# A change to a kernel

A Trainium2 kernel in Tile. Each change is traced through the code before it is run; then its result is given, and at the end why.

## The inputs

From the reference program:

~~~python
D_MODEL = 1024
BATCH = 1
SEQ = 512
DEPTH = 1
N_HEADS = 8
N_KV_HEADS = 2
HEAD_DIM = 64
GQA_GROUP = N_HEADS // N_KV_HEADS
ATTN_DIM = N_HEADS * HEAD_DIM
KV_DIM = N_KV_HEADS * HEAD_DIM
WINDOW = 128
ATTN_BLOCK = 128
ROT_DIM = HEAD_DIM // 4
ROPE_THETA = 500000.0
CONV_DIM = D_MODEL // 2
CONV_WIDTH = 3
SPLIT_SIZES = (ATTN_DIM, KV_DIM, KV_DIM, CONV_DIM, CONV_DIM, CONV_DIM, D_MODEL, D_MODEL)
PROJ_WIDTH = sum(SPLIT_SIZES)
SPLIT_POINTS = tuple(int(v) for v in np.cumsum(SPLIT_SIZES)[:-1])
N_GROUPS = 4
EXPERTS_PER_GROUP = 8
N_EXPERTS = N_GROUPS * EXPERTS_PER_GROUP
TOP_K = 2
D_FF_EXPERT = D_MODEL // 4
MOE_BLOCK = 128
NORM_EPS = 1e-6
MASK_VALUE = -1e30
DEPTH_2 = 2
GRID_W = 64
Q_BLOCK = 128
ROPE_THETA_2 = 10000.0
EPS = 1e-6
A_HEADS = 8
A_KV_HEADS = 2
B_HEADS = 8
B_Q_RANK = 384
B_KV_RANK = 256
B_NOPE = 64
B_ROPE = 32
B_V = 64
C_HEADS = 16
C_WIN_ROWS = 8
C_WIN_COLS = 16
D_FF = 4 * D_MODEL
A_Q = A_HEADS * HEAD_DIM
A_KV = A_KV_HEADS * HEAD_DIM
def setup_inputs(seed=0):
    out = dict(first_inputs(seed))
    for name, value in second_inputs(seed + 1).items():
        if name != "x":
            out[name + "_2"] = value
    return out
def setup_inputs(seed=0):
    import zlib
    import numpy as np
    out = dict(_drawn_inputs(seed))
    spreads = {}
    factors = {'q_norm_g': 7.567,
     'k_norm_g': 8.0,
     'attn_sink': 8.0,
     'b_router_group': 7.907,
     'b_router_expert': 5.142,
     'norm_mix_2': 4.155,
     'ev_a_q_norm_2': 8.0,
     'ev_a_k_norm_2': 8.0,
     'ev_b_q_norm_2': 8.0,
     'ev_b_kv_norm_2': 8.0,
     'od_rpb_2': 7.115}
    for name, (base, spread) in spreads.items():
        noise = np.random.default_rng([zlib.crc32(name.encode()), seed]).standard_normal(out[name].shape)
        drawn = base * np.exp(spread * noise) if base else spread * noise
        out[name] = __import__('jax').numpy.asarray(drawn.astype(out[name].dtype))
    for name, factor in factors.items():
        out[name] = (out[name] * factor).astype(out[name].dtype)
    return out
~~~

## The kernel

This version passes the check below. Parts that the changes do not touch are left out, as marked.

~~~python
from contextlib import ExitStack
import numpy as np
import concourse.bass as bass
import concourse.tile as tile
from concourse import mybir
F32 = mybir.dt.float32
F32R = mybir.dt.float32r
BF = mybir.dt.bfloat16
I32 = mybir.dt.int32
AF = mybir.ActivationFunctionType
OP = mybir.AluOpType
AX = mybir.AxisListType
T = 512
# ... lines 14 to 20 left out
class Core:
    def __init__(self, ctx, tc, aps):
# ... lines 23 to 25 left out
        self.slab = ctx.enter_context(tc.tile_pool(name="slab", bufs=1))
        self.wp = ctx.enter_context(tc.tile_pool(name="wp", bufs=1))
        self.tmp = ctx.enter_context(tc.tile_pool(name="tmp", bufs=1))
        self.ps = ctx.enter_context(tc.tile_pool(name="ps", bufs=1, space=bass.MemoryType.PSUM))
        self.dram = ctx.enter_context(tc.tile_pool(name="dr", bufs=1, space=bass.MemoryType.DRAM))
        self.jobs = []
        self.groups = []
        self.n_dma = 0
        raw = lambda: self.wp.tile([128, 2048], F32, name="raw", tag="raw", bufs=NRAW)
# ... lines 35 to 39 left out
        self.side = []
        self.due = []
        self.ratio = 1.0
        self.raw = {}
        self.spl = {}
    def add_job(self, ap, blocks, split=True, ring=0):
        j = len(self.jobs)
        self.jobs.append((ap, ring))
        gs, off = [], 0
        for w, n in blocks:
            if not split:
                gs.append((off, w * n, w))
                off += w * n
                continue
            while n:
                k = min(n, SPL // w)
                gs.append((off, w * k, w))
                off += w * k
                n -= k
        gs = [(j, o, n, w, split, i == len(gs) - 1) for i, (o, n, w) in enumerate(gs)]
        return gs
    def _dma(self):
        while self.n_dma < len(self.jobs):
# ... lines 63 to 77 left out
    def _split(self, upto):
        nc = self.nc
        while self.n_split < len(self.groups) and self.n_split <= upto:
            j, off, n, w, split, last = self.groups[self.n_split]
            if not split or j not in self.raw:
# ... lines 83 to 86 left out
            nc.scalar.copy(h[:, :n], r)
# ... lines 88 to 92 left out
    def blk_w(self, ahead=NSPL - 1):
        g = self.cur
        j, off, n, w, split, last = self.groups[g]
# ... lines 96 to 105 left out
    def take_raw(self):
        j = self.groups[self.cur][0]
# ... lines 108 to 118 left out
    def mark(self, label):
        pass
    def pool(self, es, name, side="left"):
        return es.enter_context(self.tc.tile_pool(name=name, bufs=1, side=side, reuse_waits="tile"))
    def bank(self, tag="acc"):
        bufs = {"acc": 2, "S": 3, "T": 2, "O": 1}[tag]
        return self.ps.tile([128, 512], F32, name="ps" + tag, tag=tag, bufs=bufs)
    def t512(self, dt=F32, tag="t", bufs=7, pool=None):
        return (pool or self.tmp).tile([128, 512], dt, name=tag, tag=tag, bufs=bufs)
    def run(self, main):
        n = 0.0
        for _ in main:
            self.tick()
            n += self.ratio
            while n >= 1:
                n -= 1
                self.step()
        self.mark("rest")
        while self.side or self.due:
            self.tick()
            self.step()
    def later(self, n, f):
        self.due.append([n, f])
    def tick(self):
        for e in list(self.due):
# ... lines 144 to 147 left out
    def step(self):
        if self.side:
            try:
                next(self.side[0])
            except StopIteration:
                self.side.pop(0)
    def mm3(self, acc, wh, wl, xh, xl, first, last):
        nc = self.nc
        nc.tensor.matmul(acc, wh, xh, start=first, stop=False)
        nc.tensor.matmul(acc, wh, xl, start=False, stop=False)
        nc.tensor.matmul(acc, wl, xh, start=False, stop=last)
    def block(self, nk, xh, xl, acc, first=True, last=True, x0=0):
        for k in range(nk):
# ... lines 161 to 163 left out
            yield
    def split(self, src, h, l, scale=None):
        nc = self.nc
        if scale is None:
            nc.scalar.copy(h, src)
            nc.vector.tensor_sub(l, src, h)
        else:
            nc.scalar.activation(h, src, AF.Copy, scale=scale)
            nc.vector.scalar_tensor_tensor(l, src, scale, h, op0=OP.mult, op1=OP.subtract)
# ... lines 173 to 190 left out
    def norm_tokens(self, s, n=D):
        t = self.bank("T")
        self.token_sums(s, self.ones[:, 0:1], 1, t, 0)
# ... lines 194 to 198 left out
    def rows(self, cols, t, p0=0, p1=128):
        for i in range(4):
            self.nc.tensor.matmul(t[p0:p1, i * 128:i * 128 + 128], cols[:, i:i + 1].to_broadcast([128, p1 - p0]),
                                  self.ident, start=True, stop=True)
    def row_tile(self, cols):
        out = self.tmp.tile([128, T], F32, name="rstd", tag="rstd", bufs=1)
        t = self.bank("T")
        self.rows(cols, t)
        self.nc.scalar.copy(out, t)
        return out
    def norm_begin(self, g0):
        H = self.slab.tile([128, NB, T], F32R, name="xh", tag="H")
        L = self.slab.tile([128, NB, T], F32R, name="xl", tag="L")
        s = self.tmp.tile([128, T], F32, name="ss", tag="ss", bufs=1)
        def done(d, xd):
            self.split(xd, H[:, d], L[:, d], self.gains[:, g0 + d:g0 + d + 1])
            self.square(s, xd, d)
        return H, L, s, done
    def square(self, s, x, d):
        if d == 0:
            self.nc.scalar.activation(s, x, AF.Square)
        else:
            q = self.t512()
            self.nc.scalar.activation(q, x, AF.Square)
            self.nc.gpsimd.tensor_add(s, s, q)
# ... lines 224 to 226 left out
def setup(c):
# ... lines 228 to 232 left out
    c.ident, c.ones, c.blk = cst[:, 0:128], cst[:, 128:256], cst[:, 256:384]
FC = 4
def ffn_jobs(c, name):
    w = c.a[name]
    for j in range(w.shape[0]):
        c.groups += c.add_job(w[j], [(128, 16)])
def ffn(c, X, H, L, s, finish):
    nc = c.nc
    c.mark("ffn")
    with c.tc.tile_pool(name="ffn", bufs=1, reuse_waits="tile") as pool:
        us = {}
        st = {}
        def evac(acc, uh, ul):
            r = c.t512()
            r2 = c.t512()
            u = c.t512()
# ... lines 249 to 251 left out
            c.split(u, uh, ul)
# ... lines 253 to 257 left out
        def rows():
            st["r2"] = c.row_tile(st["q"])
        def up(ch):
# ... lines 261 to 263 left out
            for f in range(FC):
                acc = c.bank()
                yield from c.block(8, H, L, acc)
                if ch == 0 and f == 0:
                    stats()
                    c.later(4, rows)
                    c.later(4, lambda acc=acc: evac(acc, uh[:, 0], ul[:, 0]))
                else:
                    evac(acc, uh[:, f], ul[:, f])
        def down(ch):
            uh, ul = us.pop(ch)
            for d in range(NB):
                acc = c.bank()
                yield from c.block(FC, uh, ul, acc)
# ... lines 278 to 280 left out
        def main():
            yield from up(0)
            for ch in range(8):
                if ch < 7:
                    yield from up(ch + 1)
                yield from down(ch)
        c.ratio = 1.0
        c.run(main())
def final_norm(c, X, s, out):
    nc = c.nc
    c.mark("final")
    rstd = c.row_tile(c.norm_tokens(s))
    g0 = GAINS["final"]
    for d in range(NB):
        y = c.t512()
        if d % 2 == 0:
            nc.vector.scalar_tensor_tensor(y, X[:, d], c.gains[:, g0 + d:g0 + d + 1], rstd, op0=OP.mult, op1=OP.mult)
        else:
            z = c.t512()
            nc.scalar.activation(z, X[:, d], AF.Copy, scale=c.gains[:, g0 + d:g0 + d + 1])
            nc.gpsimd.tensor_mul(y, z, rstd)
        nc.sync.dma_start(out[:, d], y)
def blocks(w, mb, kb):
    return w.reshape(kb, 128, mb, 128)
def feat(v):
    return np.ascontiguousarray(v.reshape(-1, 128).T)
def lay_ffn(up, down):
    u = blocks(up, 32, 8).transpose(2, 1, 0, 3).reshape(32, 128, 1024)
# ... lines 309 to 311 left out
    for ch in range(8):
        a = u[ch * 4:ch * 4 + 4].reshape(2, 2, 128, 1024).transpose(0, 2, 1, 3).reshape(2, 128, 2048)
        b = dn[ch * 4:ch * 4 + 4].transpose(2, 1, 0, 3).reshape(2, 4, 128, 512).transpose(0, 2, 1, 3).reshape(2, 128, 2048)
        order.append((a, b))
    jobs.append(order[0][0])
    for ch in range(8):
        if ch < 7:
            jobs.append(order[ch + 1][0])
        jobs.append(order[ch][1])
    return np.concatenate(jobs)
class Heads:
    def __init__(self, c, n, cos, sin, mask):
        self.c, self.n, self.cos, self.sin, self.mask = c, n, cos, sin, mask
        self.bank = c.bank("O")
    def take(self, acc, g, b, write):
        c, nc = self.c, self.c.nc
        z = c.t512(tag="z", bufs=4, pool=c.at)
        q = c.t512()
        nc.scalar.activation(z, acc, AF.Copy, scale=g)
        nc.scalar.activation(q, acc, AF.Square)
        def sums():
            c.token_sums(q, c.blk[:, 0:128:64], 2, self.bank, 8 * b)
        def turn():
            t1 = c.t512()
            t2 = c.t512()
            nc.vector.stream_shuffle(t2, z, self.mask)
            nc.gpsimd.tensor_mul(t1, z, self.cos)
            nc.gpsimd.tensor_mul(t2, t2, self.sin)
            c.later(5, lambda: add(t1, t2))
        def add(t1, t2):
            nc.vector.tensor_add(z, t2, t1)
            write(z)
        c.later(2, sums)
        c.later(2, turn)
    def scales(self, rcol):
        c, nc = self.c, self.c.nc
        n = 2 * self.n
        r2 = c.few((4,))
        nc.vector.tensor_mul(r2, rcol, rcol)
        a = c.few((4, n))
        nc.vector.tensor_mul(a.rearrange("p i (b h) -> p b i h", h=2),
                             self.bank[:, :4 * n].rearrange("p (b i h) -> p b i h", i=4, h=2),
                             r2[:, None, :, None].to_broadcast([128, self.n, 4, 2]))
        nc.vector.tensor_scalar(a, a, 1.0 / 64, EPS, op0=OP.mult, op1=OP.add)
        y = c.rsqrt(a, (4, n))
# ... lines 357 to 368 stand in the diff
    nc.scalar.copy(vz, acc)
    def turn():
        t = c.bank("T")
        for i in range(4):
            nc.tensor.transpose(t[:, i * 128:i * 128 + 128], vz[:, i * 128:i * 128 + 128], c.ident)
        nc.vector.tensor_mul(V, t.rearrange("p (i f) -> p i f", f=128), rcol[:, :, None].to_broadcast([128, 4, 128]))
    c.later(2, turn)
def write_q(c, r, qst):
    nc = c.nc
    nc.scalar.copy(qst[0:64, 0], r[0:64])
    nc.scalar.copy(qst[64:128, 1], r[64:128])
    nc.vector.tensor_sub(qst[64:128, 0], r[0:64], qst[0:64, 0])
    nc.vector.tensor_sub(qst[0:64, 1], r[64:128], qst[64:128, 1])
def write_k(c, r, kst):
    nc = c.nc
    for h in range(2):
        s = slice(64 * h, 64 * h + 64)
        o = slice(64 - 64 * h, 128 - 64 * h)
        nc.scalar.copy(kst[s, h, 0], r[s])
        nc.scalar.copy(kst[o, h, 0], r[s])
        nc.vector.tensor_sub(kst[s, h, 1], r[s], kst[s, h, 0])
        nc.vector.tensor_sub(kst[o, h, 1], r[s], kst[s, h, 0])
def pairs_attn(c, units, scores, scale, pv, sink=None, lag=2, ready=None):
    nc = c.nc
    steps = [(u, hh, i) for u in units for hh in range(2) for i in range(4)]
    st = {}
    fin = []
    def s_step(n):
        u, hh, i = steps[n]
        if hh == 0 and i == 0:
            st[u] = dict(nm=c.at.tile([128, 4, 2], F32, name="nm", tag="nm", bufs=3),
                         sm=c.at.tile([128, 4, 2], F32, name="sm", tag="sm", bufs=3), p={})
        d = st[u]
        nm = d["nm"][:, i, hh:hh + 1]
        p = c.at.tile([128, c.pw], F32, name="p", tag="p", bufs=c.pbufs)
        src, w = scores(u, hh, i, nm, p)
        nc.scalar.activation(p[:, :w], src, AF.Exp, bias=nm, scale=scale(u, hh, i), accum_out=d["sm"][:, i, hh:hh + 1])
        d["p"][hh, i] = p
    def t_step(n):
        u, hh, i = steps[n]
# ... lines 409 to 414 left out
        for m, kb in enumerate(kbs):
            nc.tensor.transpose(t[:, m * 128:m * 128 + 128], p[:, m * 128:m * 128 + 128], c.ident)
        src = t[:, :128 * len(kbs)].rearrange("p (a b) -> p a b", b=128)
        if n % 2:
            nc.scalar.copy(pv.dst(d["pt"], hh, i), src)
        else:
            nc.vector.tensor_copy(pv.dst(d["pt"], hh, i), src)
        if hh == 1 and i == 3:
            fin.append((n, u))
    def f_step(u):
# ... lines 425 to 433 left out
        yield
        o = c.bank("O")
        yield from pv.run(u, d["pt"], o)
        t = c.bank("T")
        for hh in range(2):
            c.rows(rs[:, :, hh], t, 64 * hh, 64 * hh + 64)
        rb = c.t512()
        nc.scalar.copy(rb, t)
        yield
        pv.out(u, o, rb)
        yield
    c.started = 0
    for n in range(len(steps) + lag):
        if n < len(steps):
            while ready is not None and not ready(steps[n][0]):
                yield
# ... lines 450 to 452 left out
            yield
        if n >= lag:
            t_step(n - lag)
            yield
        if fin and (n - lag > fin[0][0] or n == len(steps) + lag - 1):
            yield from f_step(fin.pop(0)[1])
    while fin:
        yield from f_step(fin.pop(0)[1])
def w_jobs(c, moe):
    a = c.a
    for j in range(9):
        c.groups += c.add_job(a["w_in_a"][j], [(128, 16)])
    for j in range(8):
        c.groups += c.add_job(a["w_gccp"][j], [(128, 12)])
    for j in range(4):
        c.groups += c.add_job(a["w_in_g"][j], [(128, 16)])
    for j in range(2):
        c.groups += c.add_job(a["w_ap"][j], [(128, 16)])
    next(moe)
    for j in range(4):
        c.groups += c.add_job(a["w_out"][j], [(128, 16)])
WSWAP = list(range(8, 16)) + list(range(8)) + list(range(16, 32))
class WindowPV:
    def __init__(self, c, V, vcol, oh, ol, bufs):
        self.c, self.V, self.vcol, self.oh, self.ol, self.bufs = c, V, vcol, oh, ol, bufs
# ... lines 478 to 480 left out
        return self.c.at.tile([128, 2, 12, 128], F32, name="pt", tag="pt", bufs=self.bufs)
# ... lines 482 to 484 left out
    def run(self, u, pt, o):
        nc = self.c.nc
        for kb in range(4):
            q = self.kbs(kb)
            for hh in range(2):
                v = self.vcol(u, hh)
                nc.tensor.matmul(o[64 * hh:64 * hh + 64, q[0] * 128:q[-1] * 128 + 128],
                                 self.V[:, kb, v:v + 64],
                                 pt[:, hh, 3 * kb + q[0] - kb + 1:3 * kb + q[-1] - kb + 2, :],
                                 start=kb == 0, stop=kb == 3, skip_group_check=True)
            yield
    def out(self, u, o, rb):
        t = self.c.t512()
        self.c.nc.vector.tensor_mul(t, o, rb)
        self.c.split(t, self.oh[:, u], self.ol[:, u])
class FullPV(WindowPV):
    def kbs(self, i):
        return range(4)
    def alloc(self, u):
        return self.c.slab.tile([128, 2, 4, T], F32, name="pt", tag="X")
    def dst(self, pt, hh, i):
        return pt[:, hh, :, i * 128:i * 128 + 128]
    def run(self, u, pt, o):
        for kb in range(4):
            for hh in range(2):
                v = self.vcol(u, hh)
                self.c.nc.tensor.matmul(o[64 * hh:64 * hh + 64], self.V[:, kb, v:v + 64], pt[:, hh, kb],
                                        start=kb == 0, stop=kb == 3, skip_group_check=True)
            yield
def window(c):
    nc, a = c.nc, c.a
    G = c.gains
    c.mark("win")
# ... lines 518 to 540 left out
    kst = pool.tile([128, 2, 2, T], F32R, name="kst")
    V = pool.tile([128, 4, 128], F32, name="V")
    nsink = pool.tile([128, 8], F32, name="nsink")
    nc.vector.tensor_scalar(nsink, G[:, GAINS["sink"]:GAINS["sink"] + 8], -1.0, None, op0=OP.mult)
    st = {}
    def scores(u, hh, i, nm, sm):
        h = 2 * u + hh
        kv = u // 2
        lo, hi = max(0, i - 1), min(3, i + 1)
        w = (hi - lo + 1) * 128
        p = c.bank("S")
        for part in range(2):
            nc.tensor.matmul(p[:, :w], qst[:, u, hh, i * 128:i * 128 + 128],
                             kst[:, kv, part, lo * 128:hi * 128 + 128], start=part == 0, stop=part == 1)
        m0 = (lo - i + 1) * 128
        nc.vector.tensor_tensor_reduce(out=sm[:, :w], in0=p[:, :w], in1=wm[:, m0:m0 + w], scale=1.0,
                                       scalar=-3e38, op0=OP.add, op1=OP.max, accum_out=nm)
        nc.vector.tensor_scalar(nm, nm, st["nf"][:, i, h:h + 1], nsink[:, h:h + 1], op0=OP.mult, op1=OP.min)
        return sm[:, :w], w
    def attn():
        yield from pairs_attn(c, range(4), scores, lambda u, hh, i: st["f"][:, i, 2 * u + hh:2 * u + hh + 1],
                              WindowPV(c, V, lambda u, hh: u // 2 * 64, oh, ol, 2),
                              sink=lambda u: G[:, None, GAINS["sink"] + 2 * u:GAINS["sink"] + 2 * u + 2]
                              .to_broadcast([128, 4, 2]))
        es2.close()
    def evac(acc, out=None):
        z = c.t512(tag="z2", bufs=4, pool=pool2) if out is None else out
        nc.vector.tensor_mul(z, acc, st["rstd"])
        return z
    heads = Heads(c, 5, wcos, wsin, WSWAP)
    def stats():
        st["rcol"] = c.norm_tokens(s)
    def rows():
        st["rstd"] = c.row_tile(st["rcol"])
    def scales():
        f = heads.scales(st["rcol"])
        st["f"] = pool.tile([128, 4, 8], F32, name="fq")
# ... lines 578 to 586 stand in the diff
        c.ratio = 0.6
        for m in range(6):
            acc = c.bank()
            yield from c.block(8, H, L, acc)
            if m == 0:
                stats()
                c.later(4, rows)
                heads.take(acc, G[:, GAINS["k"]:GAINS["k"] + 1], 0, keep_k)
            elif m == 1:
                v_tokens(c, acc, V, st["rcol"])
            else:
                heads.take(acc, G[:, GAINS["q"]:GAINS["q"] + 1], m - 1, lambda r, j=m - 2: write_q(c, r, qst[:, j]))
        c.later(5, scales)
        for j in range(4):
            zs = []
            for m in range(3):
                acc = c.bank()
                yield from c.block(8, H, L, acc)
                zs.append(evac(acc))
                if m == 1:
                    u = c.t512()
                    cv = c.t512()
                    nc.gpsimd.tensor_mul(u, zs[0], zs[1])
                    cw = lambda t: G[:, GAINS["convw"] + 4 * t + j:GAINS["convw"] + 4 * t + j + 1]
                    nc.scalar.activation(cv, u, AF.Identity, bias=G[:, GAINS["convb"] + j:GAINS["convb"] + j + 1],
                                         scale=cw(1))
                    nc.vector.scalar_tensor_tensor(cv[:, 1:], u[:, :T - 1], cw(0), cv[:, 1:], op0=OP.mult, op1=OP.add)
                    nc.vector.scalar_tensor_tensor(cv[:, :T - 1], u[:, 1:], cw(2), cv[:, :T - 1], op0=OP.mult, op1=OP.add)
            co = c.t512()
            nc.gpsimd.tensor_mul(co, cv, zs[2])
            c.split(co, ch[:, j], cl[:, j])
        for d in range(NB):
            acc = c.bank()
            yield from c.block(8, H, L, acc)
            z = evac(acc)
            nc.scalar.activation(z, z, AF.Tanh, scale=0.5)
            acc = c.bank()
            yield from c.block(4, ch, cl, acc)
            nc.vector.scalar_tensor_tensor(mg[:, d], z, 1.0, acc, op0=OP.add, op1=OP.mult)
        for d in range(NB):
            acc = c.bank()
            yield from c.block(8, H, L, acc)
# ... lines 629 to 639 left out
    def main2():
        for d in range(NB):
            acc = c.bank()
            yield from c.block(4, oh, ol, acc)
            t = c.t512()
            t2 = c.t512()
            nc.vector.scalar_tensor_tensor(t, sga[:, d], 1.0, acc, op0=OP.add, op1=OP.mult)
            nc.gpsimd.tensor_add(t2.rearrange("p (c r) -> p r c", r=8), t.rearrange("p (r c) -> p r c", r=8),
                                 mg[:, d].rearrange("p (r c) -> p r c", r=8))
            c.split(t2, mh[:, d], ml[:, d], 0.5)
    c.run(main2())
    es1.close()
    m = c.moe = Moe(c)
    X = c.slab.tile([128, NB, T], F32, name="x", tag="X")
    nn = outproj(c, mh, ml, X, xres, m.norm)
    es3.close()
    return X, nn
def load_res(c, pool, res):
    xr = pool.tile([128, NB, T], F32, name="xres")
    for d in range(NB):
        c.nc.gpsimd.dma_start(xr[:, d], res(d))
    return xr
def outproj(c, mh, ml, X, xr, norm):
    nc = c.nc
    nn = {}
    c.mark("out")
    def main():
        c.ratio = 0
        for d in range(NB):
            acc = c.bank()
            yield from c.block(8, mh, ml, acc)
            if d == 0:
                nn["n"] = norm()
            nc.vector.tensor_add(X[:, d], acc, xr[:, d])
            nn["n"][3](d, X[:, d])
    c.run(main())
    return nn["n"][:3]
def l0_jobs(c):
# ... lines 678 to 691 stand in the diff
    def __getitem__(self, ix):
        return self.blocks[ix[1]]
def l0(c, nn, res, norm):
    nc, a, G = c.nc, c.a, c.gains
    H, L, s = nn
    c.mark("l0")
    es = ExitStack()
    pool2 = c.pool(es, "ev2")
    qa = pool2.tile([128, 4, 2, T], F32R, name="qa")
    ob = pool2.tile([128, 4, 2, T], F32R, name="ob")
    es1 = ExitStack()
    pool = c.pool(es1, "ev")
    c.at, c.pbufs, c.pw = pool, 3, 512
    cs = pool.tile([128, 4, T], F32, name="cs")
    nc.gpsimd.dma_start(cs, a["evcs"])
    kA = pool.tile([128, 2, 2, T], F32R, name="kA", tag="kv")
    VA = pool.tile([128, 4, 128], F32, name="VA")
    cq = pool.tile([128, 2, 3, T], F32R, name="cq")
    ckv = pool.tile([128, 2, 2, T], F32R, name="ckv", tag="qb", bufs=2)
    st = {}
    def scores_a(u, hh, i, nm, p):
        h = 2 * u + hh
        t = c.bank("S")
        for part in range(2):
            nc.tensor.matmul(t, qa[:, u, hh, i * 128:i * 128 + 128], kA[:, u // 2, part], start=part == 0, stop=part == 1)
        nc.vector.tensor_reduce(nm, t, axis=AX.X, op=OP.max)
        nc.vector.tensor_scalar(nm, nm, st["nf"][:, i, h:h + 1], None, op0=OP.mult)
        return t, T
    qbs = {}
    kb = {}
    bsc = 96.0 ** -0.5
    def scores_b(u, hh, i, nm, p):
        h = 2 * u + hh
        t = c.bank("S")
        k = kb[h // 4]
# ... lines 727 to 751 stand in the diff
            r2 = c.few((4,))
            nc.vector.tensor_mul(r2, st["rcol"], st["rcol"])
            v = c.few((4,))
            nc.vector.tensor_mul(v, t[:, :4], r2)
            nc.vector.tensor_scalar(v, v, 1.0 / (128 * n), EPS, op0=OP.mult, op1=OP.add)
            o = pool.tile([128, 4], F32, name=tag)
            nc.vector.tensor_mul(o, c.rsqrt(v, (4,)), st["rcol"])
            st[tag] = o
        c.later(3, scale)
    heads = Heads(c, 5, cs[:, 0], cs[:, 1], ASWAP)
    def stats():
        st["rcol"] = c.norm_tokens(s)
    def rows():
        st["rstd"] = c.row_tile(st["rcol"])
    def keep_k(r):
        st["k"] = r
    def scales():
        f = heads.scales(st["rcol"])
        st["f"] = pool.tile([128, 4, 8], F32, name="fq")
# ... lines 771 to 780 stand in the diff
            acc = c.bank()
            yield from c.block(8, H, L, acc)
            if m == 0:
                stats()
                c.later(4, rows)
                heads.take(acc, G[:, GAINS["ak"]:GAINS["ak"] + 1], 0, keep_k)
            elif m == 1:
                v_tokens(c, acc, VA, st["rcol"])
            else:
                heads.take(acc, G[:, GAINS["aq"]:GAINS["aq"] + 1], m - 1, lambda r, j=m - 2: write_q(c, r, qa[:, j]))
        c.later(5, scales)
        c.mark("l0 latent")
        yield from latent(2, GAINS["bkv"], ckv, "rkv")
        yield from latent(3, GAINS["bq"], cq, "rq")
# ... lines 795 to 811 stand in the diff
        nc.vector.tensor_scalar(st["nfb"], st["rq"], -bsc, None, op0=OP.mult)
        for m in range(4):
            acc = c.bank()
            yield from c.block(2, ckv[:, 0], ckv[:, 1], acc)
            for hh in range(2):
                z = c.t512(tag="z", bufs=4, pool=pool)
                r = slice(64 * hh, 64 * hh + 64)
                h = 2 * m + hh
                nc.vector.tensor_mul(z[:64], acc[r], rkv[r])
                c.split(z[:64], kb[h // 4][:64, h % 4, 0], kb[h // 4][:64, h % 4, 1])
        w = [c.blk_w(NSPL - 2), c.blk_w(NSPL - 2)]
        VB = pool.tile([128, 4, T], F32, name="VB", tag="kv")
        for i in range(4):
            acc = c.bank()
            for k in range(2):
                x = [ckv[:, part, k, i * 128:i * 128 + 128] for part in range(2)]
                wh, wl = w[k]
                nc.tensor.matmul(acc, x[0], wh, start=k == 0, stop=False)
                nc.tensor.matmul(acc, x[0], wl, start=False, stop=False)
                nc.tensor.matmul(acc, x[1], wh, start=False, stop=k == 1)
                yield
            nc.scalar.activation(VB[:, i], acc, AF.Copy, scale=st["rkv"][:, i:i + 1])
        pv = FullPV(c, VB, lambda u, hh: (2 * u + hh) * 64, ob[:, :, 0], ob[:, :, 1], 1)
        c.side.append(pairs_attn(c, range(4), scores_b, lambda u, hh, i: st["fb"][:, i:i + 1], pv,
                                 ready=lambda u: u in qbs))
        c.mark("l0 uq")
        c.ratio = 3
        for u in range(4):
            while u >= 2 and c.started < u - 1:
                yield
            q = pool.tile([128, 2, 2, T], F32R, name="qb", tag="qb", bufs=2)
            for hh in range(2):
# ... lines 844 to 852 stand in the diff
    xr = load_res(c, c.pool(es, "evx"), res)
    X = c.slab.tile([128, NB, T], F32, name="x", tag="X")
    nn = outproj(c, Cat(qa[:, :, 0], ob[:, :, 0]), Cat(qa[:, :, 1], ob[:, :, 1]), X, xr, norm)
    es.close()
    return X, nn
def lay_l0(i):
# ... lines 859 to 871 stand in the diff
    t = np.arange(T)
    tp = perm(t)
    row, col = tp // 64, tp % 64
    cs = np.zeros((4, 128, T), np.float32)
    parts = [rope_consts(10000.0, 32, row), rope_consts(10000.0, 32, col)]
# ... lines 877 to 884 stand in the diff
    for j in range(4):
        c.groups += c.add_job(a["od_v"][j], [(512, 4)])
    for j in range(8):
        c.groups += c.add_job(a["od_qk"][j], [(128, 16)])
    for j in range(4):
        c.groups += c.add_job(a["od_out"][j], [(128, 16)])
def l1(c, nn, res, norm):
    nc, a, G = c.nc, c.a, c.gains
    H, L, s = nn
    c.mark("l1")
    es = ExitStack()
    pool2 = c.pool(es, "od2")
    oh = pool2.tile([128, 8, T], F32R, name="oh")
    ol = pool2.tile([128, 8, T], F32R, name="ol")
    es1 = ExitStack()
    pool = c.pool(es1, "od")
    c.at, c.pbufs, c.pw = pool, 4, 384
    st = {}
    msk = pool.tile([128, 896], F32, name="msk")
    nc.scalar.dma_start(msk, a["odmask"])
    V = c.slab.tile([128, 4, D], F32, name="V", tag="X")
    rp = a["rpb"]
    raw = {}
    bms = {}
    def load_bias(g):
        raw[g] = pool.tile([128, 8, 4, 48], F32, name="bias", tag="bias", bufs=2)
        for qr in range(8):
            src = bass.AP(tensor=rp.tensor, offset=rp.offset + (g * 15 + qr) * 256,
                          ap=[[1, 16], [64, 32], [1, 48]])
            nc.gpsimd.dma_start(raw[g][qr::8].rearrange("p a b c -> p (a b) c"), src)
    def bias(h):
        b = raw[h // 4][:, ::-1, h % 4, ::-1]
        m = pool.tile([128, 896], F32, name="bm", tag="bm", bufs=3)
        for o, c0, n in ((0, 0, 48), (384, 16, 32), (640, 0, 32)):
            nc.gpsimd.tensor_tensor(m[:, o:o + 8 * n].rearrange("p (c r) -> p c r", r=8),
                                    b[:, :, c0:c0 + n].rearrange("p r c -> p c r"),
# ... lines 921 to 938 left out
    def main():
        load_bias(0)
        for half in range(2):
            accs = [c.bank(t) for t in (("S", "S", "S", "acc"), ("acc", "T", "T", "O"))[half]]
            for k in range(8):
# ... lines 944 to 949 left out
                if half == 0 and k == 2:
                    st["rcol"] = c.norm_tokens(s)
                if half == 0 and k == 5:
                    st["rstd"] = c.row_tile(st["rcol"])
            for i in range(4):
                nc.scalar.activation(V[:, i, half * 512:half * 512 + 512], accs[i], AF.Copy,
                                     scale=st["rcol"][:, i:i + 1])
        c.side.append(pairs_attn(c, range(8), scores, lambda u, hh, i: 1.0,
                                 WindowPV(c, V, lambda u, hh: (2 * u + hh) * 64, oh, ol, 1),
                                 ready=lambda u: u in qk))
        c.mark("l1 pairs")
        for u in range(8):
# ... lines 962 to 965 left out
            yield from c.block(8, H, L, acc)
            z = c.t512(tag="z", bufs=2, pool=pool)
            nc.vector.scalar_tensor_tensor(z, acc, 0.125, st["rstd"], op0=OP.mult, op1=OP.mult)
# ... lines 969 to 971 left out
            yield from c.block(8, H, L, acc)
            while u >= 1 and c.started < u:
                yield
            z = c.t512(tag="z", bufs=2, pool=pool)
            nc.vector.tensor_mul(z, acc, st["rstd"])
            k = pool.tile([128, 2, 2, T], F32R, name="k", tag="k", bufs=1)
            write_k(c, z, k)
# ... lines 979 to 983 left out
    X = c.slab.tile([128, NB, T], F32, name="x", tag="X")
# ... lines 985 to 987 left out
def lay_l1(i):
    o = {}
    w = i["od_w_qkv_2"][0]
    v = w[:, 2048:].reshape(2, 4, 128, 2, 512)
    o["od_v"] = v.transpose(3, 0, 2, 1, 4).reshape(4, 128, 2048)
    o["od_qk"] = mblocks(w, [x for p in range(8) for x in (p, 8 + p)], 2)
    o["od_out"] = mblocks(i["od_w_out_2"][0], list(range(8)), 2)
    r = np.zeros((4, 15, 4, 64), np.float32)
    r[:, :, :, 16:47] = i["od_rpb_2"][0].reshape(4, 4, 15, 31).transpose(0, 2, 1, 3)[:, ::-1, :, ::-1]
    o["rpb"] = r
    return o
def l1_constants():
    qc = np.repeat(np.arange(16), 8)[:, None]
    out = []
    for i, k0, n in ((1, 0, 48), (0, 0, 32), (3, 32, 32)):
        c = 16 * i + qc
        cs = np.clip(c - 8, 0, 48)
        kc = np.repeat(np.arange(k0, k0 + n), 8)[None]
        out.append(np.where((kc >= cs) & (kc < cs + 16), 0, NEG).astype(np.float32))
    return {"odmask": np.concatenate(out, axis=1)}
# ... lines 1008 to 1011 left out
def moe_jobs(c):
    gs = {}
    def piece(n, ring):
        w = c.a["e_w"][n // 3]
        o = 2 * (n % 3)
        if ring:
            gs[n] = c.add_job(w[o:o + 2].rearrange("e p n -> p e n"), [(4096, 1)], split=False, ring=ring)
        else:
            gs[n] = sum((c.add_job(w[o + e], [(2048, 1)], split=False, ring=0) for e in range(2)), [])
# ... lines 1021 to 1023 left out
    yield
# ... lines 1025 to 1029 left out
    for n in order:
        c.groups += gs[n]
    yield
def moe_order():
    o = []
    for p in range(NP + 1):
        if p < NP:
            o += [3 * p, 3 * p + 1]
        if p:
            o.append(3 * p - 1)
    return o
class Moe:
# ... lines 1042 to 1068 left out
    def norm(self):
        c, nc = self.c, self.c.nc
        s = c.tmp.tile([128, T], F32, name="ss", tag="ss", bufs=1)
        self.lacc = c.bank("O")
        c.split(self.wr, self.wh, self.wl)
        g0 = GAINS["norm2"]
        def done(d, xd):
            h, l = c.t512(F32R), c.t512(F32R)
            c.split(xd, h, l, c.gains[:, g0 + d:g0 + d + 1])
            c.square(s, xd, d)
            def pe():
# ... lines 1080 to 1083 left out
                hr = c.t512()
                nc.scalar.copy(hr, t)
                nc.scalar.dma_start(self.hrows.rearrange("(b p) d -> p b d", p=128)[:, :, d * 128:d * 128 + 128],
                                    hr.rearrange("p (b d) -> p b d", d=128))
            c.later(4, pe)
# ... lines 1089 to 1091 left out
    def first(self, name, src, mx, desc, n):
# ... lines 1093 to 1097 left out
        nc.vector.tensor_reduce(vm, v, axis=AX.X, op=OP.max)
# ... lines 1099 to 1101 left out
    def route(self, s):
        c, nc = self.c, self.c.nc
        rcol = c.norm_tokens(s)
        lg = c.t512()
        nc.scalar.copy(lg[:36], self.lacc[:36])
# ... lines 1107 to 1115 left out
        nc.vector.tensor_reduce(gm, gl, axis=AX.X, op=OP.max)
# ... lines 1117 to 1123 left out
        nc.vector.tensor_reduce(ei, sel.rearrange("p b (g e) -> p b e g", e=8), axis=AX.X, op=OP.add)
        m1 = self.small("m1", 4)
        m2 = self.small("m2", 4)
        nc.vector.tensor_reduce(m1, ei, axis=AX.X, op=OP.max)
# ... lines 1128 to 1130 left out
        nc.vector.tensor_reduce(m2, e2, axis=AX.X, op=OP.max)
# ... lines 1132 to 1155 left out
    def gates(self):
# ... lines 1157 to 1159 left out
        nc.vector.tensor_reduce(cm, pt[:, 128:160], axis=AX.X, op=OP.max)
# ... lines 1161 to 1168 left out
        nc.vector.tensor_reduce(gs, eg, axis=AX.X, op=OP.add)
# ... lines 1170 to 1205 left out
        si = self.pool.tile([128, 4, 2], F32, name="st", tag="st", bufs=2)[:, :n]
# ... lines 1207 to 1215 left out
    def slots2(self, n, oh, info, gate, rs):
# ... lines 1217 to 1221 left out
        nc.vector.tensor_reduce(gate[0:64], si[0:64, :, 0:3], axis=AX.X, op=OP.add)
        nc.vector.tensor_reduce(gate[64:128], si[64:128, :, 3:6], axis=AX.X, op=OP.add)
        nc.vector.tensor_reduce(rs, si[:, :, 6:9], axis=AX.X, op=OP.add)
    def gather(self, idg):
        xg = self.pool2.tile([128, D], F32, name="xg", tag="xg", bufs=2)
        self.c.nc.gpsimd.indirect_dma_start(out=xg, out_offset=None, in_=self.hrows,
                                            in_offset=bass.IndirectOffsetOnAxis(ap=idg, axis=0))
# ... lines 1229 to 1242 left out
        acc = c.bank("S")
# ... lines 1244 to 1255 left out
    def turn_hid(self, hd):
# ... lines 1257 to 1261 left out
        nc.scalar.copy(ht, t[:, :256].rearrange("p (f s) -> p f s", s=128))
        return ht
    def down(self, ht, ws, gate, Y):
        c, nc = self.c, self.c.nc
        for half in range(2):
            acc = c.bank("O" if half else "acc")
            for f in range(2):
                for e in range(2):
                    o = f * 1024 + half * 512
                    nc.tensor.matmul(acc[64 * e:64 * e + 64], ht[:, f, 64 * e:64 * e + 64], ws[e][:, o:o + 512],
                                     start=f == 0, stop=f == 1, skip_group_check=True)
            sl = slice(half * 512, half * 512 + 512)
# ... lines 1274 to 1281 left out
        acc = c.bank("S")
# ... lines 1283 to 1323 left out
                    Y = c.slab.tile([128, 2, D], F32R, name="by", tag="H")
# ... lines 1325 to 1332 left out
def moe(c, X, nn, next_g):
    nc = c.nc
    c.mark("moe")
# ... lines 1336 to 1355 left out
    held = []
    def w():
        release()
        j, r = c.take_raw()
        held.append(j)
# ... lines 1361 to 1363 left out
        held.append(j)
        return [r, r2]
    def release():
        while held:
            c._free(held.pop(0))
    comb = lambda q, d: m.comb(X, d, [(Y[q], C[q]), (Y[q + 1], C[q + 1])])
    c.mark("experts")
# ... lines 1371 to 1373 left out
    for p in range(NP + 1):
# ... lines 1375 to 1386 left out
        ds = [] if q < 0 else list(range(4)) if o % 2 == 0 else list(range(4, 8))
# ... lines 1388 to 1406 left out
    for d in range(NB):
        if d == 0:
            c.mark("lastcomb")
# ... lines 1410 to 1417 left out
def lay_moe(i):
    o = {}
    wr = np.concatenate([i["w_router_group"][0], i["w_router_expert"][0]], axis=1)
    o["w_r"] = wr.reshape(8, 128, 36).transpose(1, 0, 2)
    o["rbias"] = np.broadcast_to(np.concatenate([i["b_router_group"][0], i["b_router_expert"][0]]), (128, 36))
    gu = np.concatenate([i["w_gate_e"][0], i["w_up_e"][0]], axis=2)
    gu = gu.reshape(NP, 2, 2, 4, 128, 512).transpose(0, 2, 1, 4, 3, 5).reshape(NP, 4, 128, 2048)
    dn = i["w_down_e"][0].reshape(NP, 2, 2, 128, 1024).transpose(0, 1, 3, 2, 4).reshape(NP, 2, 128, 2048)
    o["e_w"] = np.concatenate([gu, dn], axis=1)
    return o
def moe_constants():
    m = np.zeros((128, 664), np.float32)
# ... lines 1430 to 1438 left out
def feat3(w):
    return np.concatenate([feat(r) for r in w], axis=1)
def perm(x):
    return x.reshape(x.shape[:-1] + (8, 64)).swapaxes(-1, -2).reshape(x.shape)
def mblocks(w, order, per):
    kb = w.shape[0] // 128
    b = w.reshape(kb, 128, -1, 128).transpose(2, 1, 0, 3)[order]
    n = len(order) // per
    return b.reshape(n, per, 128, kb * 128).transpose(0, 2, 1, 3).reshape(n, 128, per * kb * 128)
def lay_window(i):
# ... lines 1449 to 1451 left out
    o["w_gccp"] = np.concatenate([mblocks(w, list(range(26, 34)), 1),
                                  mblocks(i["w_conv_proj"][0], list(range(8)), 1)], axis=2)
    o["w_in_g"] = mblocks(w, list(range(18, 26)), 2)
    o["w_ap"] = mblocks(i["w_attn_proj"][0], list(range(8)), 4)
    o["w_out"] = mblocks(i["w_out"][0], list(range(8)), 2)
    xT = i["x"][0].T.reshape(8, 128, 512).transpose(1, 0, 2)
# ... lines 1458 to 1460 left out
def lay_gains(i):
    two = lambda v: np.concatenate([v, v])[:, None]
# ... lines 1463 to 1467 left out
    return np.concatenate(cols, axis=1)
def rope_consts(theta, dim, pos):
    inv = np.power(np.float64(np.float32(theta)), (-np.arange(0, dim, 2, dtype=np.float32) / np.float32(dim)).astype(np.float64))
    ang = (pos.astype(np.float32)[None, :] * inv.astype(np.float32)[:, None]).astype(np.float64)
    cos, sin = np.cos(ang), np.sin(ang)
    return np.concatenate([cos, cos]).astype(np.float32), np.concatenate([-sin, sin]).astype(np.float32)
def constants():
    o = {}
    p = np.arange(128)
    cst = np.zeros((128, 384), np.float32)
# ... lines 1478 to 1482 left out
    wc, ws = np.ones((64, T), np.float32), np.zeros((64, T), np.float32)
# ... lines 1484 to 1489 left out
    o["wmask"] = np.where(np.abs(j[None] - 128 - p[:, None]) <= 128, 0, NEG).astype(np.float32)
    return o
def layout(i):
# ... lines 1493 to 1499 left out
    return {k: np.ascontiguousarray(v, dtype=np.float32) for k, v in o.items()}
def body(ctx, tc, a):
# ... lines 1502 to 1514 left out
    X, nn = window(c)
    nn = moe(c, X, nn, GAINS["mix0"])
    X, nn = l0(c, nn, lambda d: c.xdr[:, d], lambda: c.norm_begin(GAINS["ffn0"]))
# ... lines 1518 to 1524 left out
    X, nn = l1(c, box["n"][:3], lambda d: c.xdr2[:, d], lambda: c.norm_begin(GAINS["ffn1"]))
    s = c.tmp.tile([128, T], F32, name="ss", tag="ss", bufs=1)
    def fin1(d):
        c.square(s, X[:, d], d)
    ffn(c, X, *nn, fin1)
    final_norm(c, X, s, a["out"])
def kernel(**inputs):
# ... lines 1532 to 1540 left out
    o = r.results[0]["out"].transpose(1, 0, 2).reshape(D, 64, 8)
    return np.ascontiguousarray(o.transpose(2, 1, 0).reshape(1, T, D))
~~~

## The check

Each version is built for the chip and then run in the instruction-level simulator with its race detector on. The run must end, and the outputs must be finite and agree with the reference within bounds. A version can fail by a data race, a semaphore race, a deadlock, NaN or inf, wrong values, a read of memory that it has not written, or a refusal by the build. The simulator fills memory that was never written with NaN and refuses most reads of bytes that still belong to an earlier tile. Tile gives a tile its slot at its first write; tiles of one tag take their slots in the order in which the code first writes them, while other ready work may be reordered; a deadlock over slots is found when the kernel is built.

## Change 1, to the kernel above

~~~diff
--- before.py
+++ after.py
@@ -357,12 +357,18 @@
         f = c.at.tile([128, 4, n], F32, name="f")
         nc.vector.tensor_mul(f, y, rcol[:, :, None].to_broadcast([128, 4, n]))
         return f
-    def scale_k(self, r, f):
+    def scale_k(self, r, f, kst, go):
         c, nc = self.c, self.c.nc
-        t = c.bank("T")
-        for h in range(2):
-            c.rows(f[:, :, h], t, 64 * h, 64 * h + 64)
-        nc.vector.tensor_mul(r, r, t)
+        def rows():
+            t = c.bank("T")
+            for h in range(2):
+                c.rows(f[:, :, h], t, 64 * h, 64 * h + 64)
+            c.later(2, lambda: mul(t))
+        def mul(t):
+            nc.vector.tensor_mul(r, r, t)
+            write_k(c, r, kst)
+            c.later(6, go)
+        c.later(6, rows)
 def v_tokens(c, acc, V, rcol):
     nc = c.nc
     vz = c.t512()
@@ -578,9 +584,7 @@
         st["nf"] = pool.tile([128, 4, 8], F32, name="nfq")
         nc.vector.tensor_scalar(st["f"], f[:, :, 2:], 0.125, None, op0=OP.mult)
         nc.vector.tensor_scalar(st["nf"], f[:, :, 2:], -0.125, None, op0=OP.mult)
-        heads.scale_k(st["k"], f[:, :, 0:2])
-        write_k(c, st["k"], kst)
-        c.side.append(attn())
+        heads.scale_k(st["k"], f[:, :, 0:2], kst, lambda: c.side.append(attn()))
     def keep_k(r):
         st["k"] = r
     def main():
@@ -678,14 +682,13 @@
     a = c.a
     for j in range(5):
         c.groups += c.add_job(a["ev_a"][j], [(128, 16)])
-    c.groups += c.add_job(a["ev_b"], [(128, 8), (32, 8)])
+    c.groups += c.add_job(a["ev_b"], [(128, 16)])
     c.groups += c.add_job(a["ev_ukv"], [(128, 8), (512, 2)])
     for j in range(2):
-        c.groups += c.add_job(a["ev_uq"][j], [(96, 12)])
+        c.groups += c.add_job(a["ev_uq"][j], [(128, 12)])
     for j in range(4):
         c.groups += c.add_job(a["ev_out"][j], [(128, 16)])
 ASWAP = list(range(16, 32)) + list(range(16))
-BSWAP = list(range(8, 16)) + list(range(8)) + list(range(24, 32)) + list(range(16, 24))
 class Cat:
     def __init__(self, *tiles):
         self.blocks = [t[:, i] for t in tiles for i in range(t.shape[1])]
@@ -727,25 +730,17 @@
         q = qbs[u]
         qs = slice(i * 128, i * 128 + 128)
         for n, (x, y) in enumerate(((0, 0), (1, 0), (0, 1))):
-            nc.tensor.matmul(t, q[:96, hh, x, qs], k[:96, h % 4, y], start=n == 0, stop=n == 2)
+            nc.tensor.matmul(t, q[:, hh, x, qs], k[:, h % 4, y], start=n == 0, stop=n == 2)
         nc.vector.tensor_reduce(nm, t, axis=AX.X, op=OP.max)
         nc.vector.tensor_scalar(nm, nm, st["nfb"][:, i:i + 1], None, op0=OP.mult)
         return t, T
-    def rope32(z):
-        r = slice(64, 96)
-        rot = c.t512()
-        t1 = c.t512()
-        nc.vector.stream_shuffle(rot[r], z[r], BSWAP)
-        nc.gpsimd.tensor_mul(t1[r], z[r], cs[r, 2])
-        nc.gpsimd.tensor_mul(rot[r], rot[r], cs[r, 3])
-        nc.vector.tensor_add(z[r], rot[r], t1[r])
     def latent(n, g0, dst, tag):
         ss = c.tmp.tile([128, T], F32, name="ss", tag="ss", bufs=1)
         for m in range(n):
             acc = c.bank()
             yield from c.block(8, H, L, acc)
+            c.square(ss, acc, m)
             c.split(acc, dst[:, 0, m], dst[:, 1, m], G[:, g0 + m:g0 + m + 1])
-            c.square(ss, acc, m)
         def scale():
             t = c.bank("T")
             c.token_sums(ss, c.ones[:, 0:1], 1, t, 0)
@@ -771,10 +766,9 @@
         st["nf"] = pool.tile([128, 4, 8], F32, name="nfq")
         nc.vector.tensor_scalar(st["f"], f[:, :, 2:], 0.125, None, op0=OP.mult)
         nc.vector.tensor_scalar(st["nf"], f[:, :, 2:], -0.125, None, op0=OP.mult)
-        heads.scale_k(st["k"], f[:, :, 0:2])
-        write_k(c, st["k"], kA)
-        c.side.append(pairs_attn(c, range(4), scores_a, lambda u, hh, i: st["f"][:, i, 2 * u + hh:2 * u + hh + 1],
-                                 FullPV(c, VA, lambda u, hh: u // 2 * 64, qa[:, :, 0], qa[:, :, 1], 1)))
+        heads.scale_k(st["k"], f[:, :, 0:2], kA, lambda: c.side.append(
+            pairs_attn(c, range(4), scores_a, lambda u, hh, i: st["f"][:, i, 2 * u + hh:2 * u + hh + 1],
+                       FullPV(c, VA, lambda u, hh: u // 2 * 64, qa[:, :, 0], qa[:, :, 1], 1))))
     def main():
         c.ratio = 1.6
         for m in range(6):
@@ -795,17 +789,24 @@
         c.mark("l0 kr")
         acc = c.bank()
         yield from c.block(8, H, L, acc)
+        csr = c.t512()
+        nc.gpsimd.tensor_mul(csr, cs[:, 3], st["rstd"])
+        rkv = c.row_tile(st["rkv"])
         z = c.t512(tag="z", bufs=4, pool=pool)
-        nc.vector.tensor_mul(z[64:96], acc[:32], st["rstd"][:32])
-        rkv = c.row_tile(st["rkv"])
-        rope32(z)
         krs = pool.tile([128, 2, T], F32R, name="krs")
-        c.split(z[64:96], krs[64:96, 0], krs[64:96, 1])
         kb[0] = c.slab.tile([128, 4, 2, T], F32R, name="kb0", tag="H")
         kb[1] = c.slab.tile([128, 4, 2, T], F32R, name="kb1", tag="L")
-        for x in range(2):
-            for h in range(4):
-                nc.gpsimd.dma_start(kb[x][64:96, h], krs[64:96])
+        def rope_k():
+            r, o = slice(64, 128), slice(0, 64)
+            t = c.t512()
+            nc.vector.tensor_mul(z[r], acc[o], csr[o])
+            nc.vector.tensor_mul(t[r], acc[r], csr[r])
+            nc.vector.tensor_add(z[r], z[r], t[r])
+            c.split(z[r], krs[r, 0], krs[r, 1])
+            for x in range(2):
+                for h in range(4):
+                    nc.gpsimd.dma_start(kb[x][r, h], krs[r])
+        c.later(3, rope_k)
         st["fb"] = pool.tile([128, 4], F32, name="fb")
         st["nfb"] = pool.tile([128, 4], F32, name="nfb")
         nc.vector.tensor_scalar(st["fb"], st["rq"], bsc, None, op0=OP.mult)
@@ -844,9 +845,8 @@
                 acc = c.bank()
                 yield from c.block(3, cq[:, 0], cq[:, 1], acc)
                 z = c.t512(tag="z", bufs=4, pool=pool)
-                nc.scalar.copy(z[:96], acc[:96])
-                rope32(z)
-                c.split(z[:96], q[:96, hh, 0], q[:96, hh, 1])
+                nc.vector.tensor_mul(z, acc, cs[:, 2])
+                c.split(z, q[:, hh, 0], q[:, hh, 1])
             qbs[u] = q
     c.run(main())
     es1.close()
@@ -859,13 +859,16 @@
     o = {}
     w = i["ev_w_in_2"][0]
     o["ev_a"] = mblocks(w[:, :1408], [4, 5, 0, 1, 2, 3, 9, 10, 6, 7], 2)
-    kr = w[:, 1408:].reshape(8, 128, 32).transpose(1, 0, 2).reshape(128, 256)
+    half = lambda v: np.concatenate([v, v[..., [8, 9, 10, 11, 12, 13, 14, 15, 0, 1, 2, 3, 4, 5, 6, 7,
+                                               24, 25, 26, 27, 28, 29, 30, 31, 16, 17, 18, 19, 20, 21, 22, 23]]], axis=-1)
+    kr = half(w[:, 1408:]).reshape(8, 128, 2, 1, 32).repeat(2, 3).transpose(1, 0, 2, 3, 4).reshape(128, 1024)
     o["ev_b"] = np.concatenate([mblocks(w[:, :1408], [8], 1)[0], kr], axis=1)
     ukv = i["ev_b_w_ukv_2"][0].reshape(256, 8, 128)
     v = ukv[:, :, 64:].reshape(2, 128, 512).transpose(1, 0, 2).reshape(128, 1024)
     o["ev_ukv"] = np.concatenate([mblocks(ukv[:, :, :64].reshape(256, 512), [0, 1, 2, 3], 4)[0], v], axis=1)
     uq = i["ev_b_w_uq_2"][0].reshape(3, 128, 8, 96)
-    o["ev_uq"] = uq.reshape(3, 128, 2, 4, 96).transpose(2, 1, 3, 0, 4).reshape(2, 128, 1152)
+    uq = np.concatenate([uq[..., :64], half(uq[..., 64:])], axis=-1)
+    o["ev_uq"] = uq.reshape(3, 128, 2, 4, 128).transpose(2, 1, 3, 0, 4).reshape(2, 128, 1536)
     o["ev_out"] = mblocks(i["ev_w_out_2"][0], list(range(8)), 2)
     return o
 def l0_constants():
@@ -877,8 +880,9 @@
     for x in range(2):
         cs[x] = np.tile(np.concatenate([parts[0][x], parts[1][x]]), (2, 1))
     parts = [rope_consts(10000.0, 16, row), rope_consts(10000.0, 16, col)]
-    for x in range(2):
-        cs[2 + x, 64:96] = np.concatenate([parts[0][x], parts[1][x]])
+    cos, sin = (np.concatenate([parts[0][x], parts[1][x]]) for x in range(2))
+    cs[2] = np.concatenate([np.ones((64, T), np.float32), cos, sin])
+    cs[3] = np.concatenate([cos, cos, sin, sin])
     return {"evcs": cs.transpose(1, 0, 2)}
 def l1_jobs(c):
     a = c.a
~~~

### Trace

**Step 1. Hunks.**
- `scale_k`: becomes deferred: `rows` (a "T" bank) after 6 ticks, `mul` with `write_k` 2 later, `go` 6 later.
- `window.scales`: passes `kst` and the start of `attn()` as `go`.
- `l0_jobs`: `ev_b` becomes `(128, 16)`, `ev_uq` `(128, 12)`; `BSWAP` goes.
- `scores_b`: contracts over 128 partitions of `q` and `k` instead of 96.
- `rope32` removed; in `latent`, `square` moves before `split`.
- `l0.scales`: same deferral with `kA` and the `pairs_attn` of A.
- kr part: new `csr` (tag "t"); `rope_k` deferred 3 ticks reads `acc`, `csr`, writes `z`, `krs`, `kb[x][64:128]`.
- uq loop: one `tensor_mul` with `cs[:, 2]`, `q` written on all partitions.
- `lay_l0`, `l0_constants`: widened `kr`, `uq`, and `cs[2]`, `cs[3]`.

**Step 2. Arithmetic.** The old rope was `z*cos + swap(z)*sin`, with `half`'s index list equal to `BSWAP`. The new `kr` block per k holds columns [x, x, swap x, swap x], 32 each, so `acc` rows follow that. `cs[3]` is [cos, cos, sin, sin]. `z[64:128] = acc[0:64]*csr[0:64] + acc[64:128]*csr[64:128]` gives rope(k)·rstd twice. For q, `acc` rows are [nope 64, x 32, swap x 32] times [1, cos, sin]. The dot over 64:128 is (x·cos)·kr + (swap x·sin)·kr = rope(q)·rope(k). `bsc` stays 96^-0.5. The score is the same quantity.

**Step 3. Job sizes.** `ev_b`: 1024 + 1024 = 2048 = 128×16, filling `raw` [128, 2048]. `ev_uq`: 4 heads × 3 k × 128 = 1536 = 128×12, order (partition, head, k, column), matching `block(3, ...)` per head. Group sizes depend on `SPL`, which is left out; `min(n, SPL // w)` handles width 128 as for `ev_a`.

**Step 4. Operands of `rope_k`.** `tensor_mul(z[r], acc[o], csr[o])` has one PSUM and one SBUF input, both from partition 0, output from 64. The Trainium skill ("VectorE: DVE Perf Modes") states that the back end compares the start partitions of the SBUF inputs; there is one here. `tensor_add(z[r], z[r], t[r])` has both at 64. `csr` on GpSimd reads SBUF only. `kb[:64]` comes from the m loop, `kb[64:128]` from the DMA of `krs[r]`, both parts written by `split`. Every byte that `scores_b` reads has a writer.

**Step 5. When does `rope_k` run?** One tick per yield of `main`. After `c.later(3, rope_k)` the loop `for m in range(4)` runs `acc = c.bank()` and `block(2, ...)`, two yields each.
- m = 0: yields 1 and 2, then `z`, `split` into `kb[0][:64, 0..1]`.
- m = 1: `c.bank()` is called; `block` runs k = 0, then yield 3.

The body of `tick` and the body of `block` are left out. The printed part puts `yield` at the end of the k loop, so the matmul writes of k = 0 precede yield 3. With the entry firing on the third tick, `rope_k` is traced after the first write of the m = 1 accumulator.

**Step 6. Which `acc` does `rope_k` read?** `rope_k` is defined inside `main` and takes no default argument. `acc` is a local of `main`, so the closure reads the name when it is called. `main` rebinds it: `acc = c.bank()` in the m loop. The first two ticks come with `acc` bound to the m = 0 bank, the third with the m = 1 bank. On any tick from the first, the name no longer denotes the kr accumulator. The passing `ffn` code binds `lambda acc=acc:` for its deferred `evac`; `rope_k` lacks that. So `rope_k` reads the ukv projection of heads 2 and 3, half accumulated (k = 0 only), and the kr result is never read.

**Step 7. Which `z`?** `z` is also rebound in `main`: `z = c.t512(tag="z", bufs=4, pool=pool)` in the hh loop. At tick 3 it is the tile of m = 0, hh = 1, written on `[:64]`. `rope_k` writes `z[64:128]` and then reads it, so no unwritten bytes are touched. The `z` allocated before `rope_k` is never written and takes no slot. `r` is assigned inside `rope_k` and is local there. `csr` is never rebound.

**Step 8. How does this fail?**
- Slots: with the late binding, "acc" (bufs 2) suffices here. The kr tile has no reader and releases after its matmuls, so m = 1 gets a slot. No cycle arises here.
- Unwritten read: k = 0 with `start=first` writes the whole [128, 512] bank, so the data read is finite.
- Race: the VectorE reads are traced between k = 0 and k = 1; Tile orders the read after the first matmuls and the k = 1 matmuls after the read. The Trainium skill ("PSUM — Partial Sum Buffer") says that hardware allows a synchronised read of a partial sum inside an accumulation group, and that VectorE does not alter the written-bits. On the hardware the group continues correctly.

On the hardware the rope part of every B key is then a wrong finite value. Softmax subtracts the row maximum through `nfb`, so the exponent stays at or below zero. With the 8× gains on the B norms, the attention weights differ widely from the reference.

**Step 9. `csr` lifetime.** Tag "t" has 7 slots. Between `csr` and its read, `main` allocates no other "t" tile, but at ratio 1.6 three or four side steps run, and `f_step`/`out` take two "t" tiles. Fewer than 7 follow, so `t` in `rope_k` finds a slot. `rkv = row_tile(...)` reuses "rstd" (bufs 1) after `csr`, the last reader of the old tile, is traced.

**Step 10. Deferred `scale_k`.** `t` of tag "T" (bufs 2) is held for 2 ticks. In `window`, attention has not started and the conv loop takes no "T" bank. In `l0`, `scales` fires about 5 ticks into `latent`, `rows` at 11, `mul` at 13; the `rkv` `scale` fires near 19, after. `st["k"]` is a "z" tile (bufs 4): blocks 0, 1, 2, 3, 4 allocate five, and `write_q` frees block 1's, so k's slot is held longer without blocking, as no further "z" is written until the kr part. `f` and `r` are parameters, bound at the call.

**Step 11. Later start of attention A.** `go` fires near tick 19 instead of 5. `VB` shares tag "kv" with `kA`, and is first written about tick 60. A has 32 score steps and near 100 yields. By tick 60, (60−19)×1.6 ≈ 66 side steps have run, so some `scores_a` reads of `kA` are traced after the `VB` write, on TensorE behind the VB matmuls. Before the change, 55×1.6 = 88 steps covered the 64 score and transpose yields plus three `f_step` runs of about 7, or 85. Now they do not. `VB[:, i]` waits for the release of `kA`, which needs those later matmuls; "acc" tiles stay held until the VB copies run, and the uq loop waits on them. The score matmuls use "S" banks and ScalarE, and Tile may reorder ready work, so A can finish. The lines fixing the yield count are left out; a build deadlock is possible, not shown.

**Step 12. `latent` order.** `square` and `split` both only read `acc`; Tile serialises the two engines on the bank.

**Step 13. Weighing.** The closure fault of step 6 holds on every schedule and, on the hardware, yields finite wrong keys. The slot cycle of step 11 would be met earlier, at build, but rests on scheduling that the printed lines do not fix. The forecast is a completed run with wrong values, with a deadlock as the second possibility.

Verdict before the run: it gives wrong values (chance of passing: 4 in 100).

### Result

The version deadlocked.

~~~text
DeadlockException: Deadlock detected!
Tile raw_6916 (needed by I-6917, InstDMACopy from kernel.py::71) is waiting for a slot of tag 'raw' (without tag= or offset=, a tile's tag is its name) of pool 'wp' (bufs=3); all of that tag's slots are held by raw_6144, raw_6388, raw_6639.
Tile psacc_6863 (needed by I-6864, InstMatmult from kernel.py::830) is waiting for a slot of tag 'acc' of pool 'ps' (bufs=2); all of that tag's slots are held by psacc_6812, psacc_6839.
Tile pt_6850 (needed by I-6856, InstTensorCopy from kernel.py::427) is waiting for a slot of tag 'X' of pool 'slab' (bufs=1); all of that tag's slots are held by pt_6590.
Tile VB_6811 (needed by I-6838, InstActivation from kernel.py::834) is waiting for a slot of tag 'kv' of pool 'ev' (bufs=1); all of that tag's slots are held by kA_5677.
If the tiles on a line above must be live at the same time, raise bufs= for their tag or give some of them another tag.
  line 1542, in kernel: with tile.TileContext(nc) as tc, ExitStack() as ctx:
~~~

## Trying a fix

Step 11: VB_6811 waits for kA_5677, whose remaining score matmuls are traced behind VB's psacc_6812 and psacc_6839. The side queue must drain before VB. Step 6's rebound acc, with z likewise, needs binding; two ticks then let rope_k precede the m = 1 bank.

~~~diff
--- before.py
+++ after.py
@@ -797,5 +797,5 @@
         kb[0] = c.slab.tile([128, 4, 2, T], F32R, name="kb0", tag="H")
         kb[1] = c.slab.tile([128, 4, 2, T], F32R, name="kb1", tag="L")
-        def rope_k():
+        def rope_k(acc=acc, z=z):
             r, o = slice(64, 128), slice(0, 64)
             t = c.t512()
@@ -807,5 +807,5 @@
                 for h in range(4):
                     nc.gpsimd.dma_start(kb[x][r, h], krs[r])
-        c.later(3, rope_k)
+        c.later(2, rope_k)
         st["fb"] = pool.tile([128, 4], F32, name="fb")
         st["nfb"] = pool.tile([128, 4], F32, name="nfb")
@@ -821,4 +821,6 @@
                 nc.vector.tensor_mul(z[:64], acc[r], rkv[r])
                 c.split(z[:64], kb[h // 4][:64, h % 4, 0], kb[h // 4][:64, h % 4, 1])
+        while c.side:
+            yield
         w = [c.blk_w(NSPL - 2), c.blk_w(NSPL - 2)]
         VB = pool.tile([128, 4, T], F32, name="VB", tag="kv")
~~~

Every read of `kA` is now traced before the first write of `VB`, so the slot of "kv" frees without any later matmul. No tile is added. The bound `acc` keeps the kr bank live beside the m = 0 bank, which fills "acc" exactly. The remaining risks are the firing tick, which rests on a left-out body, and a later fault that the deadlock hid, perhaps in the slots of "z" or "t". A pass is likelier than not. Chance of passing: 77 in 100.

The patched version passed the check.

The run confirms that the patched version builds and gives right values; it was not run on a chip. The wait cures the fault, but drains more than `kA`'s reads: A's last transposes and `f_step` runs are also traced before `VB`, so they are no longer interleaved in the code with the VB and uq loops. The deferrals stay. Neither the binding nor the shorter delay was tested alone; the latter's firing tick rests on the left-out `tick`.

## Why change 1 failed

A tile that waits for a one-slot tag deadlocks when the work that would free the slot must itself wait, through any chain, for that tile. Being traced ahead of that work is not enough: in the passing kernel a unit's `pt` is first written, in code order, before the `pv.run` that frees the previous one. Slots of one tag go by first write in code order, and `body` enters `tc.manual_schedule()`, which keeps each engine's instructions in code order, so the order of `main` and of the side steps decides.

Before the change, A started 14 ticks earlier, about 22 side steps at ratio 1.6. That likely put all reads of `kA` before the `VB` write, by a margin of a few steps that no line enforced.

On a chip. The build stops while the instructions are being ordered, so no program exists and nothing reaches a chip.

The trace in hindsight. Step 11 found the place but left the deadlock as a mere possibility: "Tile may reorder ready work, so A can finish." It checked only the "S" banks and ScalarE, and never asked whether A's remaining matmuls are ready. A unit's `pt` comes through `FullPV.alloc` from tag "X", which has one slot in `slab`, and the VB matmuls stall on "acc" (2 slots), whose readers write `VB`. The `pt` that holds "X" is freed by the `pv.run` matmuls, which `f_step` traces after the next unit's first `t_step`, and so most likely behind the stalled VB matmul; the messages do not print their numbers. These lines were printed, and the step's own estimate already put `kA` reads after the `VB` write.

Two counts were loose. The last score step follows 31 score yields, 29 transpose yields and three `f_step` runs of 7, so it is about side step 82 rather than 85. `VB` is first written near tick 58 (16 + 24 + 8 + 8 + 2), not 60, which gives about 62 side steps rather than 66, and about 85 rather than 88 before the change. The conclusion stands: 82 is above 62 and below 85.

Step 13 ranked the closure fault first because it was certain, although a build deadlock is met before any value is computed. The wrong values forecast from steps 6 and 7 were never run, since the patched version mends both faults at once.

To carry over. When a change delays a side generator whose tile shares a one-slot tag with a later tile, count whether all its reads are traced before the later tile's first write. If some are not, follow each tag those reads need (here "X") and each tag that the work ahead of them on their engine needs (here "acc") for a cycle before ranking any value fault.
